# A change to a kernel

A Trainium2 kernel in raw Bass. Each change is traced through the code before it is run; then its result is given, and at the end why.

## The inputs

From the reference program:

~~~python
D_MODEL = 1024
BATCH = 1
SEQ = 128
DEPTH = 2
DEC_BATCH = 1
DEC_SEQ = 256
PAST_LEN = 128
GRID_W = 64
HEAD_DIM = 64
DIFF_HEADS = 4
GQA_HEADS = 8
GQA_KV_HEADS = 2
GQA_GROUP = GQA_HEADS // GQA_KV_HEADS
DIFF_WIDTH = DIFF_HEADS * 2 * HEAD_DIM
GQA_WIDTH = GQA_HEADS * HEAD_DIM
KV_WIDTH = GQA_KV_HEADS * HEAD_DIM
MIX_WIDTH = DIFF_WIDTH + GQA_WIDTH
IN_COLS = 3 * DIFF_WIDTH + GQA_WIDTH + 2 * KV_WIDTH
IN_SPLITS = (DIFF_WIDTH, 2 * DIFF_WIDTH, 3 * DIFF_WIDTH,
             3 * DIFF_WIDTH + GQA_WIDTH, 3 * DIFF_WIDTH + GQA_WIDTH + KV_WIDTH)
D_FF = 2816
N_EXPERTS = 8
TOP_K = 2
N_DENSE = (DEPTH + 1) // 2
N_MOE = DEPTH // 2
Q_BLOCK = 128
ROPE_THETA = 10000.0
EPS = 1e-6
DEEPNORM_ALPHA = (2 * DEPTH) ** 0.25
DEEPNORM_BETA = (8 * DEPTH) ** -0.25
kernel_name = "hybrid_diffusion_diffattn_gqa_moe_step"
~~~

The reference program's inputs, by name, type and shape:

~~~text
x_prompt: float32 [1, 128, 1024]
x_sample: float32 [1, 256, 1024]
cache_a_k: float32 [1, 2, 128, 4, 2, 64]
cache_a_v: float32 [1, 2, 128, 4, 128]
cache_b_k: float32 [1, 2, 128, 2, 64]
cache_b_v: float32 [1, 2, 128, 2, 64]
c: float32 [1, 1024]
c_ctx: float32 [1024]
w_ada: float32 [2, 1024, 6144]
b_ada: float32 [2, 6144]
w_in: float32 [2, 1024, 2304]
w_out: float32 [2, 1024, 1024]
diff_lambda: float32 [2, 4, 64]
diff_subln: float32 [2, 128]
qk_norm_gain: float32 [2, 2, 64]
ln_gain: float32 [2, 2, 1024]
ln_bias: float32 [2, 2, 1024]
w_ffn_gate: float32 [1, 1024, 2816]
w_ffn_up: float32 [1, 1024, 2816]
w_ffn_down: float32 [1, 2816, 1024]
w_router: float32 [1, 1024, 8]
w_moe_gate: float32 [1, 8, 1024, 2816]
w_moe_up: float32 [1, 8, 1024, 2816]
w_moe_down: float32 [1, 8, 2816, 1024]
~~~

## The kernel

This version passes the check below. Parts that the changes do not touch are left out, as marked.

~~~python
import math
from contextlib import ExitStack
import numpy as np
import concourse.bass as bass
from concourse import mybir
F32 = mybir.dt.float32
F32R = mybir.dt.float32r
I32 = mybir.dt.int32
ALU = mybir.AluOpType
ACT = mybir.ActivationFunctionType
AX = mybir.AxisListType.X
P = 128
D = 1024
KD = D // P
DEPTH = 2
NT = 3
HD = 64
DH, GH, GKV = 4, 8, 2
# ... lines 19 to 24 left out
FC = 256
NCH = F // FC
NE = 8
GRID_W = 64
EPS = 1e-6
ALPHA = (2 * DEPTH) ** 0.25
SCALE = HD ** -0.5
TOKENS = NT * P
# ... lines 33 to 42 left out
C_ID, C_UP, C_ONES = 0, 128, 256
# ... lines 44 to 50 left out
C_PART = C_IOTA + HALF_SLOTS
C_TURN = C_PART + 2
C_LEVEL = C_TURN + 3
C_ORDER = C_LEVEL + 11
C_END = C_ORDER + 3 * 8
SLOTS_PADDED = 1088
FS = 512
NSUPER = 6
RING = 11
# ... lines 60 to 63 left out
ROW_BANKS = [4, 5, 6, 7]
HALF_ORDER = [3, 4, 5, 0, 1, 2]
# ... lines 66 to 72 stand in the diff
    return [(GRANULES * turn + 6 * sc, sc, (turn + sc) % 2 if sc < NSUPER - 1 else turn)
            for turn in range(2) for sc in range(NSUPER)]
# ... lines 75 to 81 left out
def steps_of(blocks, paired):
    out = []
    for n, (at, sc, role) in enumerate(supers_of(paired)):
        mine = [b for b, block in enumerate(blocks) if block[3] == role]
        full = [b for b in mine if blocks[b][0] == 0]
        small = [b for b in mine if blocks[b][0]]
        halves = [[(n, at, sc, b, h) for b in full] for h in range(2 if sc < NSUPER - 1 else 1)]
        small = [(n, at, sc, b, 0) for b in small]
# ... lines 90 to 98 left out
def granule_of(pos):
    sc, q = divmod(pos, 6)
    kind = "gu" if q < (4 if sc < NSUPER - 1 else 2) else "d"
# ... lines 102 to 155 left out
def build(nc, x_prompt, x_sample, cache_a_k, cache_a_v, cache_b_k, cache_b_v, c, c_ctx, w_ada,
# ... lines 157 to 160 left out
    with ctx:
        def sb(name, shape, dt=F32):
            return ctx.enter_context(nc.sbuf_tensor(name, shape, dt))
# ... lines 164 to 167 left out
        def sem(name):
            return ctx.enter_context(nc.semaphore(name))
        gu_ring, gu_ring_parts = sb_two("gu_ring", [P, GU_SLOTS, KD * 512])
        d_ring, d_ring_parts = sb_two("d_ring", [P, D_SLOTS, 2 * D])
        cst = sb("cst", [P, C_END])
        x = sb("x", [P, NT, D])
        hT, hT_parts = sb_two("hT", [P, KD, TOKENS])
        qkv_flat, qkv_flat_parts = sb_two("qkv", [P, 8192])
# ... lines 176 to 182 stand in the diff
        ada_row = sb("ada_row", [P, 512])
        gate2_rows = sb("gate2_rows", [P, 2, 512])
# ... lines 185 to 187 left out
        bada = sb("bada", [P, 512])
# ... lines 189 to 211 left out
        pairs = sb("pairs", [P, 2, NT * NE * NE])
        pair, pair2 = pairs[:, 0, :], pairs[:, 1, :]
        place = sb("place", [P, NT, NE])
        chosen = sb("chosen", [P, NT, NE])
# ... lines 216 to 233 stand in the diff
        alone = sb("alone", [P, 2, NE])
        leads = sb("leads", [P, NE])
        table_f = sb("table_f", [P, 6, TABLE])
        sched = sb("sched", [P, 6 * TABLE], I32)
        squares = sb("squares", [P, 768])
# ... lines 239 to 254 left out
        ffn_in_hi = o_parts[:, :, :].rearrange("p i d -> p (i d)").rearrange("p (k t) -> p k t", k=KD)
# ... lines 256 to 274 stand in the diff
        ring = ([gu_ring[:, k // 2, 2048 * (k % 2):2048 * (k % 2) + 2048] for k in range(2 * GU_SLOTS)]
                + [d_ring[:, k, :] for k in range(D_SLOTS)] + [qkv_flat[:, 0:2048], qkv_flat[:, 2048:4096]])
# ... lines 277 to 282 stand in the diff
        cond_loaded = sem("cond_loaded")
# ... lines 284 to 341 left out
        sched_ready = sem("sched_ready")
        hTok_mm = sem("hTok_mm")
# ... lines 344 to 352 stand in the diff
        gather_dve = sem("gather_dve")
# ... lines 354 to 356 left out
        d_freed = sem("d_freed")
# ... lines 358 to 371 stand in the diff
        y_stored = sem("y_stored")
# ... lines 373 to 431 left out
        def expert_loop(eng, at_top, run):
            on = [eng.engine]
            name = f"experts_{eng.engine.name}"
            count = nc.alloc_registers(f"{name}_t", engines=on)
            nc.regs_mov(count, 0)
            nc.br(f"{name}_top", engines=on)
            ahead = []
            last = len(VARIANTS) - 1
            with nc.body(f"{name}_top", valid_engines=on):
                t = nc.snap(count, min_val=0, max_val=NE - 1)
                variant = eng.value_load(sched[0:1, bass.ds(t + T_KIND, 1)], min_val=0, max_val=last)
                def hint(lo, hi):
                    if lo == hi:
                        ahead.append(eng.mark_branch_hint_location())
                        return
                    mid = (lo + hi) // 2
                    with eng.If(variant < mid + 1):
                        hint(lo, mid)
                    with eng.If(variant > mid):
                        hint(mid + 1, hi)
                hint(0, last)
                at_top(t, variant)
                for k in range(last):
                    eng.br_eq(variant, k, on_true=f"{name}_size{k}", on_false=f"{name}_not{k}").branch_hint(ahead[k])
                    nc.switch_bb(f"{name}_not{k}")
                eng.br(f"{name}_size{last}").branch_hint(ahead[last])
            for k, (ng, tail, partner) in enumerate(VARIANTS):
                with nc.body(f"{name}_size{k}", valid_engines=on):
                    back = eng.mark_branch_hint_location()
                    top = NE - 2 if partner else NE - 1
                    run(nc.snap(count, min_val=0, max_val=top), ng, tail, partner)
                    nc.regs_alu(count, count, 2 if partner else 1, op=ALU.add)
                    eng.br_lt(count, NE, on_true=f"{name}_top", on_false=f"{name}_out{k}").branch_hint(back)
                    nc.switch_bb(f"{name}_out{k}")
                    eng.br(f"{name}_end")
            nc.switch_bb(f"{name}_end")
        block = ctx.enter_context(nc.Block())
        @block.sync
        def _(sp):
# ... lines 471 to 536 left out
            for i in range(NT):
                sp.wait_ge(out_ready[i], 1)
                dst = y_prompt[0] if i == 0 else y_sample[0][P * (i - 1):P * i, :]
                sp.dma_start(dst, x[:, i, :]).then_inc(y_stored, 16)
            sp.wait_ge(y_stored, 16 * NT)
        @block.gpsimd
        def _(pool):
# ... lines 544 to 550 left out
            def load_params(l):
# ... lines 552 to 560 left out
                for dst, s in src:
                    pool.dma_start(dst, s).then_inc(params_loaded, 16)
            def load_ln(l, which):
                dst = ln_rows(2 * l + which)
                pool.dma_start(dst[0], ln_gain[l, which].partition_broadcast(P)).then_inc(ln_loaded, 16)
                pool.dma_start(dst[1], ln_bias[l, which].partition_broadcast(P)).then_inc(ln_loaded, 16)
            pool.memset(cond[:, :, :], 0.0).then_inc(pads_cleared, 1)
            pool.memset(bada[:, :], 0.0).then_inc(pads_cleared, 1)
            pool.dma_start(cond_raw[:, 0, :], c_ctx.rearrange("(p k) -> p k", k=KD)).then_inc(cond_loaded, 16)
            pool.dma_start(cond_raw[:, 1, :], c[0].rearrange("(p k) -> p k", k=KD)).then_inc(cond_loaded, 16)
            pool.wait_ge(pads_cleared, 2)
            pool.dma_start(bada[0:12, :], b_ada[0].rearrange("(j n) -> j n", n=512)).then_inc(bada_loaded, 16)
            pool.dma_start(cst[:, :], consts).then_inc(first_loaded, 16)
# ... lines 574 to 576 left out
            for l in range(DEPTH):
# ... lines 578 to 584 left out
                pool.dma_start(new_a_v[0, l].rearrange("t h d -> t (h d)"), qkv[:, 0, AV:BQ]).then_inc(stored, 16)
                pool.dma_start(new_b_k[0, l].rearrange("t h d -> t (h d)"), qkv[:, 0, BK:BV]).then_inc(stored, 16)
                pool.dma_start(new_b_v[0, l].rearrange("t h d -> t (h d)"), qkv[:, 0, BV:COLS]).then_inc(stored, 16)
                rstds(3, 4)
                pool.wait_ge(oT_mm, 6 * l + 6)
                load_ln(l, 0)
                rstds(3, 1)
                pool.wait_ge(x_ready, 6 * l + 3)
                if l == 0:
                    pool.wait_ge(ada_mm, 12)
                    pool.dma_start(bada[0:12, :], b_ada[1].rearrange("(j n) -> j n", n=512)).then_inc(bada_loaded, 16)
                    pool.wait_ge(ada_expanded, 16)
                    load_ln(0, 1)
# ... lines 598 to 609 stand in the diff
                pool.tensor_tensor(rstd[:, i:i + 1], var_in[:, i:i + 1], neg_half[:, i:i + 1],
# ... lines 611 to 619 left out
        def _(act):
            def copy_ada_row(l, j):
                a = 12 * l + j
                act.wait_ge(ada_mm, a + 1)
                if j >= 10:
                    dst = gate2_rows[:, j - 10, :]
                    if l:
                        act.wait_ge(ada_expanded, 16)
                else:
                    dst = ada_row[:, :]
                    if a:
                        act.wait_ge(ada_expanded, 16 * l + ada_expands_before(j))
                act.activation(dst, ps[:, piece_bank(l, j), :], ACT.Copy).then_inc(ada_row_copied, 1)
            def split_proj_weight(l, h):
                k, value, _, hi = proj_half(l, h)
# ... lines 635 to 644 left out
                act.activation(hi, value, ACT.Copy).then_inc(weight_hi, 1)
            def split_ffn_weight(q):
                ch, part = divmod(q, 3)
                value, _, hi = ffn_part(q)
# ... lines 649 to 657 left out
                act.activation(hi, value, ACT.Copy).then_inc(weight_hi, 1)
            def copy_columns(j):
                act.wait_ge(ada_expanded, 16 + j + 1)
                act.activation(mod[:, j // 2, 4 * (j % 2):4 * (j % 2) + 4, :],
                               ps[:, piece_bank(1, j), 0:8].rearrange("p (k a) -> p k a", a=2), ACT.Identity,
                               bias=cst[:, C_ONES:C_ONES + 1] if j >= 2 else 0.0).then_inc(ada_exp_copied, 1)
# ... lines 664 to 756 left out
            for l in range(DEPTH):
# ... lines 758 to 791 left out
                for i in range(NT):
                    for hf in range(2):
                        act.wait_ge(oT_mm, 6 * l + 2 * i + hf + 1)
                        act.activation(proj_in_hi[:, 4 * hf:4 * hf + 4, P * i:P * i + P],
                                       ps[:, 2 * i + hf, :].rearrange("p (k t) -> p k t", k=4),
                                       ACT.Copy).then_inc(input_hi, 1)
# ... lines 798 to 824 left out
            for n, k in enumerate(HALF_ORDER):
                act.wait_ge(hTok_mm, n + 1)
                act.activation(h_hi[:, k // 2, 512 * (k % 2):512 * (k % 2) + 512], ps[:, 1 + k, :],
                               ACT.Copy).then_inc(hTok_hi, 1)
# ... lines 829 to 845 stand in the diff
                    act.wait_ge(gather_act, 4)
                    act.wait_ge(gather_dve, 4)
                    first_columns(slice(0, P))
# ... lines 849 to 864 stand in the diff
                blocks = blocks_of(ng, tail, partner)
                steps = steps_of(blocks, partner > 0)
                _, ends = ends_of(steps, blocks)
# ... lines 868 to 873 left out
                if w > P or partner:
# ... lines 875 to 879 left out
                    ins.then_inc(hTg_rest_act, turns)
# ... lines 881 to 884 left out
                def silu_step(k):
                    _, _, sc, b, _ = steps[k]
                    rows, f = step_shape(sc, blocks[b][0])
                    act.wait_ge(gu_mm, s0 + (k + 1))
                    act.activation(hid_e[0:rows, k % 2, 0:f], ps[0:rows, 6 + k % 2, 0:f], ACT.Silu).then_inc(
                        sil_ready, counted_to(k))
                def copy_turned(k):
                    _, _, sc, b, _ = steps[k]
                    _, n = step_shape(sc, blocks[b][0])
                    act.wait_ge(hidT_mm, s0 + (k + 1))
                    act.activation(hidT_e[:, k % 2, 0:n], ps[:, 6 + k % 2, 0:n], ACT.Copy).then_inc(
                        hidT_copied, counted_to(k))
                for k in range(len(steps) + 1):
                    if k:
                        copy_turned(k - 1)
                    if k < len(steps):
# ... lines 901 to 913 stand in the diff
                    elif kind == 2:
                        ins = act.activation(y_sb[0:64, b, 0:512], ps[0:64, bank, :], ACT.Copy)
                    else:
                        for c in range(2):
# ... lines 918 to 923 stand in the diff
                act.activation(x[:, i, :], x[:, i, :], ACT.Identity, bias=shift[:, i:i + 1],
                               scale=rstd[:, i:i + 1]).then_inc(normed, 1)
        @block.vector
        def _(dve):
            chain = [0]
            n_rstd = [0]
            def link(ins):
                chain[0] += 1
                ins.then_inc(dve_step, 1)
                dve.wait_ge(dve_step, chain[0])
# ... lines 934 to 938 left out
            def copy_expansion(l, k):
                dve.wait_ge(ada_expanded, 16 * l + k + 1)
                if k < 4 or 8 <= k < 12:
                    j = k if k < 4 else k - 2
                    s = j // 2 if j < 4 else j // 2 - 1
                    dst = mod[:, s, 4 * (j % 2):4 * (j % 2) + 4, :]
# ... lines 945 to 951 left out
            def weight_rest(value, lo, hi):
                n_weight[0] += 1
                dve.wait_ge(weight_hi, n_weight[0])
                dve.tensor_tensor(lo, value, hi.bitcast(F32), ALU.subtract).then_inc(weight_lo, 1)
            def input_rest(dst, value, hi):
                n_input[0] += 1
                dve.wait_ge(input_hi, n_input[0])
                dve.tensor_tensor(dst, value, hi.bitcast(F32), ALU.subtract).then_inc(input_lo, 1)
            def tile_rest(l, i):
                part = (slice(None), slice(None), slice(P * i, P * i + P))
# ... lines 962 to 1212 left out
            dve.tensor_tensor(expo[:, :, :], logit[:, :, :], top[:, :].unsqueeze(2).broadcast_to([P, NT, NE]),
                              ALU.subtract).then_inc(top_ready, 1)
            pr3 = pair[:, :].rearrange("p (i e f) -> p i e f", i=NT, e=NE)
            pr4 = pair2[:, :].rearrange("p (i e f) -> p i e f", i=NT, e=NE)
            for i in range(NT):
                other = logit[:, i, :].unsqueeze(1).broadcast_to([P, NE, NE])
                own = logit[:, i, :].unsqueeze(2).broadcast_to([P, NE, NE])
# ... lines 1220 to 1229 left out
            dve.tensor_scalar(chosen[:, :, :], place[:, :, :], 1.5, None, ALU.is_lt).then_inc(chosen_ready, 1)
# ... lines 1231 to 1237 left out
            def rows_rest(n):
                k = HALF_ORDER[n]
                dve.wait_ge(hTok_hi, n + 1)
                dve.tensor_tensor(h_lo[:, k // 2, 512 * (k % 2):512 * (k % 2) + 512], ps[:, 1 + k, :],
                                  h_hi[:, k // 2, 512 * (k % 2):512 * (k % 2) + 512].bitcast(F32),
                                  ALU.subtract).then_inc(hTok_lo, 1)
# ... lines 1244 to 1263 left out
            link(dve.tensor_tensor(slot_of[:, :, :], slot_of[:, :, :], chosen[:, :, :], ALU.mult))
# ... lines 1265 to 1276 stand in the diff
            for hf in range(2):
                iota = cst[:, C_IOTA:C_IOTA + HALF_SLOTS]
# ... lines 1279 to 1296 left out
            order_of = cst[:, C_ORDER + NE:C_ORDER + 2 * NE]
            odd_turn = cst[:, C_ORDER + 2 * NE:C_ORDER + 3 * NE]
            link(dve.tensor_scalar(groups[:, :], size[:, :], 2.5, None, ALU.is_gt))
# ... lines 1300 to 1334 stand in the diff
            dve.scalar_tensor_tensor(out=little, in0=size[:, :], scalar=1.5, in1=some, op0=ALU.is_lt, op1=ALU.mult)
            link(dve.scalar_tensor_tensor(out=large, in0=size[:, :], scalar=1.5, in1=some, op0=ALU.is_gt, op1=ALU.mult))
# ... lines 1337 to 1346 left out
            rest, rest_turn = alone[:, 0, :], alone[:, 1, :]
# ... lines 1348 to 1356 left out
            link(dve.scalar_tensor_tensor(out=rest_turn, in0=rest_turn, scalar=counted[:, 3:4], in1=rest, op0=ALU.add,
                                          op1=ALU.mult))
# ... lines 1359 to 1413 stand in the diff
                blocks = blocks_of(ng, tail, partner)
                steps = steps_of(blocks, partner > 0)
                _, ends = ends_of(steps, blocks)
# ... lines 1417 to 1422 left out
                if w > P or partner:
# ... lines 1424 to 1426 left out
                    if partner:
                        ins = dve.tensor_copy(hT[:, 4:8, w:w + wp], hT_all[:, 4:8, bass.ds(base1, wp)])
# ... lines 1429 to 1466 stand in the diff
                    count = 1 if n < len(blocks) - 1 else turns * HELD - len(blocks) + 1
# ... lines 1468 to 1472 left out
                    else:
                        for c in range(2, 4):
# ... lines 1475 to 1490 stand in the diff
                link(dve.bn_aggr(mv_end[:, i, :], stats[:, :, :]))
# ... lines 1492 to 1502 left out
            dve.wait_ge(folded, 2 * NT)
# ... lines 1504 to 1515 left out
        def _(pe):
# ... lines 1517 to 1814 left out
            def turn_back(k):
                i, hf = divmod(k, 2)
# ... lines 1817 to 1828 stand in the diff
            for i in range(NT):
# ... lines 1830 to 1834 left out
            for i in range(NT):
                ins = pe.matmul(ps[:, 0, 64:64 + NE], cst[:, C_ONES:C_ONES + P], chosen[:, i, :],
                                start=(i == 0), stop=(i == NT - 1))
            ins.then_inc(prefix_mm, 1)
# ... lines 1839 to 1845 stand in the diff
                    m = KD * hf + kc
                    if m >= 4:
                        pe.wait_ge(gather_dve if m % 2 else gather_act, (m - 4) // 2 + 1)
                    for n, i in enumerate((2, 0, 1)):
                        for part in (h_hi, h_lo):
                            if m == 0 and part is h_lo:
                                pe.wait_ge(hTok_lo, (3, 5, 6)[n])
                            ins = pe.matmul(ps[:, GATHER_BANKS[m % 4], 0:HALF_SLOTS], part[:, i, P * kc:P * kc + P],
# ... lines 1854 to 1876 stand in the diff
                blocks = blocks_of(ng, tail, partner)
# ... lines 1878 to 1880 left out
                def landed(pos):
# ... lines 1882 to 1892 left out
                def gate_up_of(k, half):
                    _, at, sc, b, h = steps[k]
                    kind, col, _, _ = blocks[b]
# ... lines 1896 to 1935 left out
                def down_of(k):
                    n_super, at, sc, b, h = steps[k]
                    kind, _, bank, _ = blocks[b]
# ... lines 1939 to 1968 left out
                    if sc == NSUPER - 1 and n_super < len(supers_of(partner > 0)) - 1 and ends_granule(k, 0):
                        ins.then_inc(y_mm, HELD)
                    if partner and k == max(ends):
                        ins.then_inc(y_mm, HELD)
                    elif k in ends and not partner:
                        ins.then_inc(y_mm, 1 if k < max(ends) else HELD - len(blocks) + 1)
                pe.wait_ge(hTg_act, t + 1)
                for k in range(len(steps) + 1):
# ... lines 1977 to 1981 left out
                    if k:
# ... lines 1983 to 2005 stand in the diff
        "b_ada", "w_in", "w_out", "diff_lambda", "diff_subln", "qk_norm_gain", "ln_gain", "ln_bias",
# ... lines 2007 to 2018 left out
        args.append(nc.dram_tensor(name, a.shape, mybir.dt.from_np(a.dtype), kind="ExternalInput").ap())
# ... lines 2020 to 2024 left out
~~~

## The check

Each version is built for the chip and then run in the instruction-level simulator with its race detector on. The run must end, and the outputs must be finite and agree with the reference within bounds. A version can fail by a data race, a semaphore race, a deadlock, NaN or inf, wrong values, a read of memory that it has not written, or a refusal by the build. The simulator fills memory that was never written with NaN and refuses most reads of bytes that still belong to an earlier tile.

## Change 1, to the kernel above

~~~diff
--- before.py
+++ after.py
@@ -66,7 +66,9 @@
 STEPS = 33
 HELD = 4
 TABLE = 10
-T_KIND, T_BASE, T_NEXT, T_HELD, T_EVEN, T_ODD = [TABLE * k for k in range(6)]
+T_KIND, T_BASE, T_NEXT, T_ROW, T_EVEN, T_ODD = [TABLE * k for k in range(6)]
+ROWS_MAX = 1248
+STORES = 96
 def supers_of(paired):
     if not paired:
         return [(6 * sc, sc, 0) for sc in range(NSUPER)]
@@ -176,7 +178,7 @@
         qkv = qkv_flat[:, 0:NT * COLS].rearrange("p (i d) -> p i d", i=NT)
         scratch, scratch_parts = sb_two("scratch", [P, 8704])
         cache_a = sb("cache_a", [P, 2, DW])
-        small = sb("small", [P, HELD * TOKENS])
+        small = sb("small", [P, 1152])
         cache_b = small[:, 0:2 * KVW].rearrange("p (a d) -> p a d", a=2)
         o, o_parts = sb_two("o", [P, NT, D])
         gate = sb("gate", [P, 2, D])
@@ -216,18 +218,19 @@
         gates = sb("gates", [P, NT, NE])
         gsum = sb("gsum", [P, NT])
         slot_of = sb("slot_of", [P, NT, NE])
-        where = sb("where", [P, NT, 4])
+        where = sb("where", [P, NT, 2])
         where2 = sb("where2", [P, NT, 2])
         size = sb("size", [P, NE])
         groups = sb("groups", [P, NE])
         base = sb("base", [P, NE])
-        turn = sb("turn", [P, NE])
-        limit = sb("limit", [P, NE])
-        held = sb("held", [P, NE])
-        stacked = sb("stacked", [P, 9, NE])
-        ordered = sb("ordered", [P, 9, NE + 2])
-        slot_col = stacked[:, 0:5, :]
-        slot_in_turn = ordered[:, 0:5, :]
+        stacked = sb("stacked", [P, 4, NE])
+        ordered = sb("ordered", [P, 4, NE + 2])
+        padded = sb("padded", [P, NE])
+        row_base = sb("row_base", [P, 2, NE])
+        row_of = sb("row_of", [P, NT, NE])
+        row_f = sb("row_f", [P, 2, NT])
+        row_gate = sb("row_gate", [P, 2, NT])
+        row_at = sb("row_at", [P, 2, NT], I32)
         wanted = sb("wanted", [P, 2, NE])
         ahead_of = sb("ahead_of", [P, 2, NE])
         counted = sb("counted", [P, 4])
@@ -256,19 +259,16 @@
         ln_par = o_flat[:, 0:2 * D].rearrange("p (a d) -> p a d", a=2)
         mixed = o_flat[:, 2 * D:3 * D]
         pick = o_parts[:, :, :].rearrange("p i d -> p (i d)")[:, 0:NT * SLOTS].rearrange("p (i t) -> p i t", i=NT)
-        y_acc = o
+        early_rows = o
         ln_par_first = [qkv_flat[:, 6144:7168], cache_a[:, :, :].rearrange("p a d -> p (a d)")]
         ln_par_dense = [qkv_flat[:, 6144:7168], gate2_rows[:, :, :].rearrange("p a d -> p (a d)")]
         ln_par_end = [cache_a[:, :, :].rearrange("p a d -> p (a d)"), gate2_rows[:, :, :].rearrange("p a d -> p (a d)")]
         pick_first = hT[:, :, :].rearrange("p k t -> p (k t)")[:, 0:NT * HALF_SLOTS].rearrange("p (i t) -> p i t", i=NT)
         mixed_end = hT[:, :, :].rearrange("p k t -> p (k t)")[:, 0:D]
-        where_rows = [bada[:, 0:TOKENS], ada_row[:, 0:TOKENS], squares[:, 0:TOKENS], squares[:, TOKENS:2 * TOKENS]]
-        diag = gate2_rows[:, 0, :].rearrange("p (s t) -> p s t", s=4)
-        pick_gT = small[:, :].rearrange("p (b t) -> p b t", b=HELD)
-        turned = small[:, 0:9 * NE * NE].rearrange("p (n a e) -> p n a e", n=9, a=NE)
-        compared = small[:, 9 * NE * NE:11 * NE * NE].rearrange("p (n a e) -> p n a e", n=2, a=NE)
-        in_turn = small[:, 11 * NE * NE:12 * NE * NE].rearrange("p (a e) -> p a e", a=NE)
-        pick_part = pairs[:, :, :].rearrange("p a n -> p (a n)")
+        turned = small[:, 0:4 * NE * NE].rearrange("p (n a e) -> p n a e", n=4, a=NE)
+        compared = small[:, 4 * NE * NE:6 * NE * NE].rearrange("p (n a e) -> p n a e", n=2, a=NE)
+        in_turn = small[:, 6 * NE * NE:7 * NE * NE].rearrange("p (a e) -> p a e", a=NE)
+        before = small[:, 7 * NE * NE:8 * NE * NE].rearrange("p (a e) -> p a e", a=NE)
         rope_a = o_flat[:, 0:512]
         rope_b = o_flat[:, 512:1024]
         ffn_w_hi = [qkv_flat_parts[:, 0:6144], scratch_parts[:, 0:6144]]
@@ -277,6 +277,8 @@
         h_hi = qkv_flat_parts[:, 0:NT * D].rearrange("p (i d) -> p i d", i=NT)
         h_lo = qkv_flat_parts[:, 4096:4096 + NT * D].rearrange("p (i d) -> p i d", i=NT)
         y_sb = qkv_flat[:, 4096:4096 + HELD * D].rearrange("p (b d) -> p b d", b=HELD)
+        late_rows = y_sb
+        y_rows = nc.dram_tensor("y_rows", (ROWS_MAX + 4 * P, D), F32, kind="Internal").ap()
         ps = ctx.enter_context(nc.psum_tensor("ps", [P, 8, 512], F32))
         ident = cst[:, C_ID:C_ID + P]
         first_loaded = sem("first_loaded")
@@ -344,9 +346,6 @@
         hTok_hi = sem("hTok_hi")
         hTok_lo = sem("hTok_lo")
         where_ready = sem("where_ready")
-        diag_ready = sem("diag_ready")
-        rows_mm = sem("rows_mm")
-        rows_copied = sem("rows_copied")
         pick_ready = sem("pick_ready")
         gather_mm = sem("gather_mm")
         gather_act = sem("gather_act")
@@ -358,14 +357,14 @@
         hTg_act = sem("hTg_act")
         hTg_rest_act = sem("hTg_rest_act")
         hTg_rest_dve = sem("hTg_rest_dve")
-        pick_part_ready = sem("pick_part_ready")
-        pick_gT_ready = sem("pick_gT_ready")
         y_mm = sem("y_mm")
         y_act = sem("y_act")
         y_dve = sem("y_dve")
-        spread_mm = sem("spread_mm")
-        spread_added = sem("spread_added")
         folded = sem("folded")
+        rows_out = sem("rows_out")
+        rows_placed = sem("rows_placed")
+        early_landed = [sem(f"early_landed{i}") for i in range(NT)]
+        late_landed = [sem(f"late_landed{i}") for i in range(NT)]
         shift_ready = sem("shift_ready")
         normed = sem("normed")
         gained_0 = sem("gained_0")
@@ -598,12 +597,17 @@
                     load_params(1)
                 else:
                     pool.wait_ge(gather_mm, 16)
-                    pool.memset(y_sb[:, :, :], 0.0).then_inc(spread_mm, 6)
-                    pool.memset(y_acc[:, :, :], 0.0).then_inc(spread_added, 7)
                 if l == 0:
                     rstds(3, 1)
                 else:
                     load_ln(1, 1)
+            pool.wait_ge(rows_placed, 1)
+            for when, dst, landed in ((0, early_rows, early_landed), (1, late_rows, late_landed)):
+                pool.wait_ge(rows_out, STORES * (NE + when))
+                for i in range(NT):
+                    pool.indirect_dma_start(dst[:, i, :], None, y_rows[:, :],
+                                            bass.IndirectOffsetOnAxis(ap=row_at[:, when, i:i + 1], axis=0)
+                                            ).then_inc(landed[i], 16)
             for i in range(NT):
                 n_rstd[0] += 1
                 pool.wait_ge(var_ready, n_rstd[0])
@@ -829,17 +833,8 @@
                 if n == 1:
                     act.wait_ge(top_ready, 1)
                     act.activation(expo[:, :, :], expo[:, :, :], ACT.Exp).then_inc(expo_ready, 1)
-            def diag_of(i):
-                if i:
-                    act.wait_ge(rows_mm, i)
-                for q in range(4):
-                    ins = act.activation(diag[:, q, :], ident, ACT.Identity, scale=where[:, i, q:q + 1])
-                ins.then_inc(diag_ready, 1)
             def first_columns(slots):
                 act.activation(hT[:, :, 0:P], hT_all[:, :, slots], ACT.Copy).then_inc(hTg_act, 1)
-            act.wait_ge(where_ready, 1)
-            diag_of(0)
-            diag_of(1)
             for m in range(0, 16, 2):
                 if m == 8:
                     act.wait_ge(pick_ready, 2)
@@ -849,16 +844,11 @@
                 act.wait_ge(gather_mm, m + 1)
                 act.activation(hT_all[:, m % KD, HALF_SLOTS * (m // KD):HALF_SLOTS * (m // KD) + HALF_SLOTS], ps[:, GATHER_BANKS[m % 4], 0:HALF_SLOTS],
                                ACT.Copy).then_inc(gather_act, 1)
-                if m == 2:
-                    diag_of(2)
-                if m == 4:
-                    act.wait_ge(rows_mm, NT)
-                    for q in range(4):
-                        act.activation(where_rows[q], ps[:, ROW_BANKS[q], 0:TOKENS], ACT.Copy).then_inc(rows_copied, 1)
             act.wait_ge(gather_act, 8)
             act.wait_ge(gather_dve, 8)
             act.wait_ge(slots_cleared, 1)
-            act.wait_ge(sched_ready, 1)
+            act.wait_ge(sched_ready, 1).then_inc(rows_out, STORES)
+            act.wait_ge(sched_ready, 1).then_inc(y_act, HELD)
             def expert(t, ng, tail, partner):
                 turns = 2 if partner else 1
                 s0 = t * STEPS + DENSE
@@ -901,13 +891,14 @@
                         silu_step(k)
                 base2 = act.value_load(sched[0:1, bass.ds(t + T_NEXT, 1)], min_val=0, max_val=SLOTS_PADDED - P)
                 act.activation(hT[:, :, 0:P], hT_all[:, :, bass.ds(base2, P)], ACT.Copy).then_inc(hTg_act, turns)
+                rows = [act.value_load(sched[0:1, bass.ds(t + (T_ROW + role), 1)], min_val=0, max_val=ROWS_MAX)
+                        for role in range(turns)]
                 y0 = t * HELD + HELD * (turns - 1)
+                act.wait_ge(rows_out, t * STORES + STORES)
                 for n, k in enumerate(sorted(ends)):
                     b = ends[k]
                     kind, _, bank, _ = blocks[b]
                     count = 1 if n < len(blocks) - 1 else turns * HELD - len(blocks) + 1
-                    if kind:
-                        act.wait_ge(pick_gT_ready, t * HELD + turns * HELD)
                     act.wait_ge(y_mm, y0 + (n + 1))
                     if kind == 0:
                         ins = act.activation(y_sb[:, b, 0:512], ps[:, bank, :], ACT.Copy)
@@ -918,6 +909,19 @@
                             ins = act.activation(y_sb[32 * c:32 * c + 32, b, 256 * c:256 * c + 256],
                                                  ps[32 * c:32 * c + 32, bank, 0:256], ACT.Copy)
                     ins.then_inc(y_act, count)
+                act.wait_ge(y_act, t * HELD + HELD * (turns + 1))
+                act.wait_ge(y_dve, t * HELD + HELD * (turns + 1))
+                left = STORES * turns
+                for b, (kind, _, _, role) in enumerate(blocks):
+                    tall = {0: P, 1: 32, 2: 64}[kind]
+                    row = rows[role] + (0 if role else P * b)
+                    wide = D * tall // P
+                    for c in range(P // tall):
+                        act.dma_start(y_rows[bass.ds(row, tall), wide * c:wide * c + wide],
+                                      y_sb[tall * c:tall * c + tall, b, wide * c:wide * c + wide]).then_inc(rows_out, 16)
+                        left -= 16
+                if left:
+                    act.wait_ge(y_act, t * HELD + HELD * (turns + 1)).then_inc(rows_out, left)
             expert_loop(act, lambda t, variant: None, expert)
             for i in range(NT):
                 act.wait_ge(shift_ready, i + 1)
@@ -1265,12 +1269,6 @@
             dve.tensor_reduce(where[:, :, 0:1].rearrange("p i a -> p (i a)"), slot_of[:, :, :], AX, ALU.add)
             link(dve.tensor_reduce(where[:, :, 1:2].rearrange("p i a -> p (i a)"), slot_of[:, :, :], AX, ALU.max))
             link(dve.tensor_tensor(where[:, :, 0:1], where[:, :, 0:1], where[:, :, 1:2], ALU.subtract))
-            is_last = pairs[:, 0, 0:NT * NE].rearrange("p (i e) -> p i e", i=NT)
-            link(dve.tensor_tensor(is_last, slot_of[:, :, :], where[:, :, 1:2].broadcast_to([P, NT, NE]), ALU.is_equal))
-            link(dve.tensor_tensor(is_last, is_last, gates[:, :, :], ALU.mult))
-            dve.tensor_reduce(where[:, :, 3:4].rearrange("p i a -> p (i a)"), is_last, AX, ALU.add)
-            link(dve.tensor_tensor(gates[:, :, :], gates[:, :, :], is_last, ALU.subtract))
-            dve.tensor_reduce(where[:, :, 2:3].rearrange("p i a -> p (i a)"), gates[:, :, :], AX, ALU.add)
             dve.tensor_scalar(where[:, :, 0:2], where[:, :, 0:2], -1.0, None, ALU.add).then_inc(where_ready, 1)
             dve.wait_ge(where_ready, 1)
             dve.wait_ge(hTok_mm, 6)
@@ -1300,35 +1298,19 @@
             for g in range(2, 4):
                 link(dve.scalar_tensor_tensor(out=groups[:, :], in0=size[:, :], scalar=4 * g - 1.5, in1=groups[:, :],
                                               op0=ALU.is_gt, op1=ALU.add))
-            link(dve.scalar_tensor_tensor(out=limit[:, :], in0=size[:, :], scalar=32.0, in1=base[:, :],
-                                          op0=ALU.mult, op1=ALU.add))
             link(dve.scalar_tensor_tensor(out=size[:, :], in0=groups[:, :], scalar=-4.0, in1=size[:, :],
                                           op0=ALU.mult, op1=ALU.add))
             link(dve.tensor_scalar(size[:, :], size[:, :], 0.0, -1.0, ALU.max, ALU.add))
-            link(dve.scalar_tensor_tensor(out=held[:, :], in0=size[:, :], scalar=-0.5, in1=groups[:, :],
-                                          op0=ALU.is_gt, op1=ALU.add))
+            link(dve.scalar_tensor_tensor(out=padded[:, :], in0=groups[:, :], scalar=4.0, in1=size[:, :],
+                                          op0=ALU.mult, op1=ALU.add))
+            link(dve.tensor_scalar(padded[:, :], padded[:, :], 32.0, 32.0, ALU.mult, ALU.add))
             link(dve.scalar_tensor_tensor(out=size[:, :], in0=groups[:, :], scalar=3.0, in1=size[:, :],
                                           op0=ALU.mult, op1=ALU.add))
-            dve.tensor_copy(stacked[:, 5, :], base[:, :])
-            dve.tensor_copy(stacked[:, 6, :], size[:, :])
-            dve.tensor_copy(stacked[:, 7, :], held[:, :])
-            dve.tensor_copy(stacked[:, 8, :], order_of)
+            dve.tensor_copy(stacked[:, 0, :], base[:, :])
+            dve.tensor_copy(stacked[:, 2, :], size[:, :])
+            dve.tensor_copy(stacked[:, 3, :], order_of)
             dve.memset(ordered[:, :, :], 0.0)
             dve.memset(table_f[:, :, :], 0.0)
-            for b in range(3):
-                ins = dve.tensor_scalar(slot_col[:, b, :], base[:, :], cst[:, C_TURN:C_TURN + 1], float(P * b), ALU.add,
-                                        ALU.add)
-            link(ins)
-            own = pairs[:, 0, 0:3 * NE].rearrange("p (b e) -> p b e", b=3)
-            link(dve.tensor_tensor(own, slot_col[:, 0:3, :], limit[:, :].unsqueeze(1).broadcast_to([P, 3, NE]), ALU.is_lt))
-            link(dve.scalar_tensor_tensor(out=slot_col[:, 0:3, :], in0=slot_col[:, 0:3, :], scalar=1.0, in1=own,
-                                          op0=ALU.add, op1=ALU.mult))
-            link(dve.tensor_scalar(slot_col[:, 0:3, :], slot_col[:, 0:3, :], -1.0, None, ALU.add))
-            link(dve.scalar_tensor_tensor(out=turn[:, :], in0=groups[:, :], scalar=float(P), in1=base[:, :],
-                                          op0=ALU.mult, op1=ALU.add))
-            for b in range(2):
-                ins = dve.tensor_scalar(slot_col[:, 3 + b, :], turn[:, :], cst[:, C_TURN + 2 - b:C_TURN + 3 - b], None, ALU.add)
-            link(ins)
             dve.memset(hT_all[:, :, SLOTS:SLOTS_PADDED], 0.0).then_inc(slots_cleared, 1)
             gathered(5)
             large, little = wanted[:, 0, :], wanted[:, 1, :]
@@ -1359,55 +1341,64 @@
             gathered(9)
             link(dve.tensor_tensor(little, little, ahead_of[:, 1, :], ALU.add))
             link(dve.tensor_tensor(rest_turn, rest_turn, little, ALU.add))
-            link(dve.tensor_tensor(in_turn, rest_turn.unsqueeze(1).broadcast_to([P, NE, NE]),
-                                   order_of.unsqueeze(2).broadcast_to([P, NE, NE]), ALU.is_equal))
-            link(dve.tensor_tensor(turned, stacked[:, :, :].unsqueeze(2).broadcast_to([P, 9, NE, NE]),
-                                   in_turn.unsqueeze(1).broadcast_to([P, 9, NE, NE]), ALU.mult))
+            dve.tensor_tensor(in_turn, rest_turn.unsqueeze(1).broadcast_to([P, NE, NE]),
+                              order_of.unsqueeze(2).broadcast_to([P, NE, NE]), ALU.is_equal)
+            link(dve.tensor_tensor(before, rest_turn.unsqueeze(1).broadcast_to([P, NE, NE]),
+                                   rest_turn.unsqueeze(2).broadcast_to([P, NE, NE]), ALU.is_lt))
+            link(dve.tensor_tensor(before, before, padded[:, :].unsqueeze(1).broadcast_to([P, NE, NE]), ALU.mult))
+            link(dve.tensor_reduce(stacked[:, 1, :], before, AX, ALU.add))
+            link(dve.tensor_tensor(turned, stacked[:, :, :].unsqueeze(2).broadcast_to([P, 4, NE, NE]),
+                                   in_turn.unsqueeze(1).broadcast_to([P, 4, NE, NE]), ALU.mult))
             gathered(11)
             dve.tensor_scalar(leads[:, :], odd_turn, counted[:, 3:4], None, ALU.is_lt)
             link(dve.tensor_reduce(ordered[:, :, 0:NE], turned, AX, ALU.add))
-            base_t, kind_t, held_t, expert_t = [ordered[:, q, :] for q in range(5, 9)]
-            kind_f, base_f, next_f, held_f, even_f, odd_f = [table_f[:, q, :] for q in range(6)]
+            base_t, row_t, kind_t, expert_t = [ordered[:, q, :] for q in range(4)]
+            kind_f, base_f, next_f, rows_f, even_f, odd_f = [table_f[:, q, :] for q in range(6)]
             dve.tensor_tensor(kind_f[:, 0:NE], kind_t[:, 0:NE], kind_t[:, 1:NE + 1], ALU.add)
             dve.tensor_tensor(next_f[:, 0:NE], base_t[:, 2:NE + 2], base_t[:, 1:NE + 1], ALU.subtract)
             dve.tensor_tensor(odd_f[:, 0:NE], expert_t[:, 1:NE + 1], expert_t[:, 0:NE], ALU.subtract)
             dve.tensor_copy(base_f[:, 0:NE], base_t[:, 0:NE])
             dve.tensor_copy(even_f[:, 0:NE], expert_t[:, 0:NE])
-            link(dve.tensor_tensor(ahead_of[:, 0, :], held_t[:, 1:NE + 1], leads[:, :], ALU.mult))
+            link(dve.tensor_copy(rows_f[:, 0:NE], row_t[:, 0:NE]))
             gathered(13)
             link(dve.scalar_tensor_tensor(out=kind_f[:, 0:NE], in0=kind_f[:, 0:NE], scalar=5.0, in1=leads[:, :],
                                           op0=ALU.add, op1=ALU.mult))
             dve.tensor_tensor(kind_f[:, 0:NE], kind_f[:, 0:NE], kind_t[:, 0:NE], ALU.add)
-            link(dve.tensor_tensor(ahead_of[:, 0, :], ahead_of[:, 0, :], held_t[:, 0:NE], ALU.add))
             dve.tensor_tensor(next_f[:, 0:NE], next_f[:, 0:NE], leads[:, :], ALU.mult)
-            dve.tensor_tensor(ahead_of[:, 1, 0:NE - 1], ahead_of[:, 0, 0:NE - 1], ahead_of[:, 0, 1:NE], ALU.subtract)
             link(dve.tensor_tensor(alone[:, 0, :], odd_f[:, 0:NE], leads[:, :], ALU.mult))
             dve.tensor_tensor(next_f[:, 0:NE], next_f[:, 0:NE], base_t[:, 1:NE + 1], ALU.add)
-            dve.tensor_tensor(ahead_of[:, 1, 0:NE - 1], ahead_of[:, 1, 0:NE - 1], leads[:, 0:NE - 1], ALU.mult)
             link(dve.tensor_tensor(odd_f[:, 0:NE], expert_t[:, 0:NE], alone[:, 0, :], ALU.add))
-            dve.tensor_copy(held_f[:, 1:2], ahead_of[:, 0, 0:1])
-            dve.tensor_tensor(held_f[:, 2:NE + 1], ahead_of[:, 0, 1:NE], ahead_of[:, 1, 0:NE - 1], ALU.add)
             link(dve.tensor_tensor(odd_f[:, 1:NE], odd_f[:, 1:NE], alone[:, 0, 0:NE - 1], ALU.subtract))
             dve.tensor_copy(sched[:, :], table_f[:, :, :].rearrange("p a n -> p (a n)")).then_inc(sched_ready, 1)
             gathered(15)
+            link(dve.tensor_tensor(row_base[:, 0, :], stacked[:, 1, :], base[:, :], ALU.subtract))
+            link(dve.tensor_tensor(row_of[:, :, :], slot_of[:, :, :],
+                                   row_base[:, 0, :].unsqueeze(1).broadcast_to([P, NT, NE]), ALU.add))
+            link(dve.tensor_tensor(row_of[:, :, :], row_of[:, :, :], chosen[:, :, :], ALU.mult))
+            dve.tensor_reduce(row_f[:, 0, :], row_of[:, :, :], AX, ALU.add)
+            link(dve.tensor_reduce(row_f[:, 1, :], row_of[:, :, :], AX, ALU.max))
+            is_last = pairs[:, 0, 0:NT * NE].rearrange("p (i e) -> p i e", i=NT)
+            dve.tensor_tensor(row_f[:, 0, :], row_f[:, 0, :], row_f[:, 1, :], ALU.subtract)
+            link(dve.tensor_tensor(is_last, row_of[:, :, :], row_f[:, 1, :].unsqueeze(2).broadcast_to([P, NT, NE]),
+                                   ALU.is_equal))
+            link(dve.tensor_tensor(is_last, is_last, gates[:, :, :], ALU.mult))
+            dve.tensor_reduce(row_gate[:, 1, :], is_last, AX, ALU.add)
+            link(dve.tensor_tensor(gates[:, :, :], gates[:, :, :], is_last, ALU.subtract))
+            dve.tensor_reduce(row_gate[:, 0, :], gates[:, :, :], AX, ALU.add)
+            link(dve.tensor_scalar(row_f[:, :, :], row_f[:, :, :], -1.0, None, ALU.add))
+            dve.tensor_copy(row_at[:, :, :], row_f[:, :, :]).then_inc(rows_placed, 1)
             dve.wait_ge(slots_cleared, 1)
             dve.wait_ge(gather_dve, 8)
             dve.wait_ge(gather_act, 8)
-            dve.wait_ge(rows_copied, 4)
-            dve.wait_ge(sched_ready, 1)
-            def add_spread(t):
-                dve.wait_ge(spread_added, t * 6 + 1)
-                for k in range(6):
-                    dve.wait_ge(spread_mm, t * 6 + (k + 1))
-                    ya = y_acc[:, k // 2, 512 * (k % 2):512 * (k % 2) + 512]
-                    dve.tensor_tensor(ya, ya, ps[:, k, :], ALU.add).then_inc(spread_added, 1)
+            dve.wait_ge(sched_ready, 1).then_inc(y_dve, HELD)
+            dve.wait_ge(rows_placed, 1)
             def fold(i):
-                dve.wait_ge(spread_added, 6 * NE + 1)
-                dve.tensor_tensor(y_acc[:, i, :], y_acc[:, i, :], gate[:, min(i, 1), :], ALU.mult).then_inc(folded, 1)
+                dve.wait_ge(early_landed[i], 16)
+                dve.scalar_tensor_tensor(out=early_rows[:, i, :], in0=early_rows[:, i, :], scalar=row_gate[:, 0, i:i + 1],
+                                         in1=gate[:, min(i, 1), :], op0=ALU.mult, op1=ALU.mult).then_inc(folded, 1)
                 dve.wait_ge(folded, 2 * i + 1)
-                dve.scalar_tensor_tensor(out=x[:, i, :], in0=x[:, i, :], scalar=ALPHA, in1=y_acc[:, i, :],
+                dve.scalar_tensor_tensor(out=x[:, i, :], in0=x[:, i, :], scalar=ALPHA, in1=early_rows[:, i, :],
                                          op0=ALU.mult, op1=ALU.add).then_inc(folded, 1)
-            dve.wait_ge(spread_added, 7)
             def expert(t, ng, tail, partner):
                 turns = 2 if partner else 1
                 s0 = t * STEPS + DENSE
@@ -1429,38 +1420,17 @@
                     ins.then_inc(hTg_rest_dve, turns)
                 else:
                     dve.wait_ge(gu_mm, s0).then_inc(hTg_rest_dve, 1)
-                for b, (kind, _, _, _) in enumerate(blocks):
-                    if kind:
-                        dve.memset(y_sb[:, b, :], 0.0)
-                if partner:
-                    dve.wait_ge(spread_added, t * 6 + 7).then_inc(spread_added, 6)
-                def gates_of(b):
-                    kind, _, _, role = blocks[b]
-                    col = slot_in_turn[:, 2 + kind if kind else b, bass.ds(t + role, 1)]
-                    out = pick_gT[:, b, :]
-                    g0 = t * HELD
-                    dve.scalar_tensor_tensor(out=out, in0=where_rows[0], scalar=col, in1=where_rows[2],
-                                             op0=ALU.is_equal, op1=ALU.mult)
-                    if b:
-                        dve.wait_ge(pick_gT_ready, g0 + b)
-                    dve.scalar_tensor_tensor(out=pick_part, in0=where_rows[1], scalar=col, in1=where_rows[3],
-                                             op0=ALU.is_equal, op1=ALU.mult).then_inc(
-                                                 pick_part_ready, 1 if b < len(blocks) - 1 else turns * HELD - b)
-                    dve.wait_ge(pick_part_ready, g0 + (b + 1))
-                    dve.tensor_tensor(out, out, pick_part, ALU.add).then_inc(
-                        pick_gT_ready, 1 if b < len(blocks) - 1 else turns * HELD - b)
                 for k, (_, _, sc, b, _) in enumerate(steps):
                     rows, f = step_shape(sc, blocks[b][0])
                     dve.wait_ge(sil_ready, s0 + (k + 1))
                     dve.tensor_tensor(hid_e[0:rows, k % 2, 0:f], hid_e[0:rows, k % 2, 0:f],
                                       ps[0:rows, 6 + k % 2, f:2 * f], ALU.mult).then_inc(
                                           hid_ready, 1 if k < len(steps) - 1 else 1 + turns * STEPS - len(steps))
-                    if 1 <= k <= len(blocks):
-                        gates_of(k - 1)
                     if 3 <= k <= 5 and not partner:
                         with dve.If(t == NE - 1):
                             fold(k - 3)
                 y0 = t * HELD + HELD * (turns - 1)
+                dve.wait_ge(rows_out, t * STORES + STORES)
                 for n, k in enumerate(sorted(ends)):
                     b = ends[k]
                     kind, _, bank, _ = blocks[b]
@@ -1475,16 +1445,14 @@
                             ins = dve.tensor_copy(y_sb[32 * c:32 * c + 32, b, 256 * c:256 * c + 256],
                                                   ps[32 * c:32 * c + 32, bank, 0:256])
                     ins.then_inc(y_dve, count)
-            def at_top(t, variant):
-                with dve.If(t > 0):
-                    add_spread(t)
-            expert_loop(dve, at_top, expert)
+            expert_loop(dve, lambda t, variant: None, expert)
             def last_rows(i):
-                dve.wait_ge(spread_mm, 6 * NE + 2 * i + 2)
-                link(dve.tensor_tensor(y_acc[:, i, :].rearrange("p (a n) -> p a n", a=2), ps[:, 2 * i:2 * i + 2, :],
-                                       gate[:, min(i, 1), :].rearrange("p (a n) -> p a n", a=2), ALU.mult))
+                dve.wait_ge(late_landed[i], 16)
+                link(dve.scalar_tensor_tensor(out=late_rows[:, i, :], in0=late_rows[:, i, :],
+                                              scalar=row_gate[:, 1, i:i + 1], in1=gate[:, min(i, 1), :],
+                                              op0=ALU.mult, op1=ALU.mult))
             def variance(i):
-                link(dve.tensor_tensor(x[:, i, :], x[:, i, :], y_acc[:, i, :], ALU.add))
+                link(dve.tensor_tensor(x[:, i, :], x[:, i, :], late_rows[:, i, :], ALU.add))
                 for a in range(2):
                     ins = dve.bn_stats(stats[:, a, :], x[:, i, 512 * a:512 * a + 512])
                 link(ins)
@@ -1817,12 +1785,6 @@
                 for m in range(4):
                     ins = pe.transpose(ps[:, 1 + k, P * m:P * m + P], hT[:, 4 * hf + m, P * i:P * i + P], ident)
                 ins.then_inc(hTok_mm, 1)
-            def rows_of(i):
-                pe.wait_ge(diag_ready, i + 1)
-                for q in range(4):
-                    ins = pe.matmul(ps[:, ROW_BANKS[q], P * i:P * i + P], cst[:, C_ONES:C_ONES + P], diag[:, q, :],
-                                    start=True, stop=True)
-                ins.then_inc(rows_mm, 1)
             for k in HALF_ORDER[:3]:
                 turn_back(k)
             pe.wait_ge(chosen_ready, 1)
@@ -1839,7 +1801,6 @@
             for k in HALF_ORDER[3:]:
                 turn_back(k)
             pe.wait_ge(hTok_lo, 3)
-            rows_of(0)
             for hf in range(2):
                 pe.wait_ge(pick_ready, hf + 1)
                 for kc in range(KD):
@@ -1854,23 +1815,7 @@
                                             pick[:, i, HALF_SLOTS * hf:HALF_SLOTS * hf + HALF_SLOTS],
                                             start=(n == 0 and part is h_hi), stop=(n == 2 and part is h_lo))
                     ins.then_inc(gather_mm, 1)
-                    if m in (1, 3):
-                        rows_of(1 + m // 2)
-            pe.wait_ge(rows_copied, 4)
             pe.wait_ge(sched_ready, 1)
-            def spread(t):
-                held_by = pe.value_load(sched[0:1, bass.ds(t + T_HELD, 1)], min_val=1, max_val=HELD)
-                pe.wait_ge(pick_gT_ready, t * HELD)
-                pe.wait_ge(y_act, t * HELD)
-                pe.wait_ge(y_dve, t * HELD)
-                for nb in range(1, HELD + 1):
-                    with pe.If(held_by == nb):
-                        for q in range(6):
-                            i, n = divmod(q, 2)
-                            for b in range(nb):
-                                ins = pe.matmul(ps[:, q, :], pick_gT[:, b, P * i:P * i + P],
-                                                y_sb[:, b, 512 * n:512 * n + 512], start=(b == 0), stop=(b == nb - 1))
-                            ins.then_inc(spread_mm, 1)
             def expert(t, ng, tail, partner):
                 turns = 2 if partner else 1
                 s0 = t * STEPS + DENSE
@@ -1983,23 +1928,14 @@
                         turn_of(k - 1)
                     if k < len(steps):
                         gate_up_of(k, 1)
-                    if k == 0 and ng == 0:
-                        with pe.If(t > 0):
-                            spread(t)
                     if k:
                         if k == 1:
                             pe.wait_ge(gather_act, 8)
                             pe.wait_ge(gather_dve, 8)
-                            pe.wait_ge(spread_added, t * 6 + 7)
+                            pe.wait_ge(y_act, t * HELD + HELD)
+                            pe.wait_ge(y_dve, t * HELD + HELD)
                         down_of(k - 1)
-                    if k == 3 and partner:
-                        pe.wait_ge(spread_mm, t * 6 + 6).then_inc(spread_mm, 6)
-            def at_top(t, variant):
-                with pe.If(t > 0):
-                    with pe.If(variant > 1):
-                        spread(t)
-            expert_loop(pe, at_top, expert)
-            spread(NE)
+            expert_loop(pe, lambda t, variant: None, expert)
 QT_AFTER = [range(0, 0), range(0, 2), range(2, 5), range(5, 11), range(11, 14)]
 EXPAND_OF = {4: [4, 5], 5: [6, 7], 6: [8], 7: [9], 8: [10], 9: [11], 10: [], 11: []}
 _INS = ["x_prompt", "x_sample", "cache_a_k", "cache_a_v", "cache_b_k", "cache_b_v", "c", "c_ctx", "w_ada",
~~~

### Trace

1. The diff in order.
- Constants: T_HELD becomes T_ROW at the same offset. ROWS_MAX=1248 and STORES=96 are new.
- `small` goes from 1536 to 1152 columns. `where` narrows to 2. `stacked`/`ordered` go to 4 rows. `padded`, `row_*` and DRAM `y_rows` (1760 rows) are new.
- `y_acc` becomes `early_rows` (o) and `late_rows` is y_sb. The diag/spread/pick_gT semaphores go. `rows_out`, `rows_placed`, `early_landed[3]` and `late_landed[3]` arrive.
- Pool: memsets go, six indirect gathers arrive.
- ACT: diag work goes. Initial increments of `rows_out` and `y_act`, and stores to y_rows, are added.
- DVE: the row table and row indices are added, the spread is removed, and fold/last_rows are rewritten.
- PE: rows_of and spread go, and `y_act`/`y_dve` waits appear at k==1.

2. Padded sizes, with `size` in 32-row units. Size 1: groups 0, size 0, padded 0*32+32=32. Size 2: 64. Size 3 or 4: groups 1, size -4g gives -1 or 0, max 0, then -1; padded (4-1)*32+32=128. Size 5: groups 1, size 0, padded 160. Size 10: groups 2, size 1, padded 320. Size 12: groups 3, padded 384. These equal the rows stored: 128 per full block plus 32 or 64 for the tail.

3. Row starts. `before[a,e]` is (rest_turn[e] < rest_turn[a])*padded[e]. The first operand is `unsqueeze(1)`, indexed by e, the second `unsqueeze(2)`, indexed by a. Its sum over e is the prefix for expert a, in stacked[:,1]. `in_turn` has no link of its own, but the linked `before` follows it on the FIFO engine before `turned` reads `in_turn`. Views of small: turned 0:256, compared 256:384, in_turn 384:448, before 448:512, all disjoint and below 1152. Other users of `small` beyond cache_b are not printed.

4. Is the unpacking aligned? stacked holds base, row, size, order; `base_t, row_t, kind_t, expert_t` reads the same order. rows_f lands at table row 3, where T_ROW points. For a pair, `t + (T_ROW + role)` picks the partner's row at t+1. Aligned.

5. Token rows. slot_of is slot+1 where chosen (the old `-1.0` line confirms it). row_of = (slot_of + row - base)*chosen, so sum minus max is the smaller row+1 and max the larger. -1.0 is applied, then a cast to I32. is_last*gates goes to row_gate[:,1] and the remainder to row_gate[:,0], matching early = 0, late = 1. Each producer is covered by a link before its consumer: row_f[0]'s reduce precedes the linked row_f[1] reduce, and row_gate[1]'s reduce precedes the linked subtract on gates.

6. Bounds. Padding wastes at most 63 rows per expert, so the total is at most 768+8*63=1272, and a start lies below that less the expert's own rows. At row max 1248, b=3 and 128 rows: 1248+384+128=1760, the exact height. Inside.

7. Store shapes. Kind 1: tall 32, wide 256, c=0..3, source y_sb[32c:32c+32, b, 256c:...], the regions ACT and DVE copy from PSUM. Kind 2: tall 64, wide 512, c=0,1; ACT's half is printed, DVE's is not. Unwritten y_sb parts are never stored, so the removed memset is not needed. Six single stores at most (two full plus a 32-row tail), 96 = STORES, left 0. A pair with two full and two 32-row tails has 10 stores, 160 of 192. No negative `left` follows from the kind formula, which gives no tail at groups 3.

8. y_act/y_dve. Start 4. At t=0 PE's k==1 wait is 4, met. Expert 0 single adds 4, giving 8; ACT's store wait is 0+4*2=8. A pair adds 8; its wait is t*4+12, right. At t=7: the PE wait is 32, the store wait 36. The PE wait guards the first down matmul against copies of the previous expert's banks, replacing spread_added. Gather banks are covered by gather_act/gather_dve 8 there. Gate/up banks 6 and 7 lost the rows_copied wait, but its reader (the where_rows copy) is gone. Hidden rows once in bank 6 were drained by hTok_lo 3.

9. rows_out. Start 96. ACT and DVE wait 96t+96 before overwriting y_sb. That value needs every earlier store, since each expert's total is exactly 96*turns; `left` fires early but cannot substitute for a missing 16. At t=0 the wait is 96, met. At t=7 it is 768, and the end is 864. Late gathers wait 864: all stores have read y_sb and landed. Overwriting y_sb is safe.

10. Does the early gather at 768 hold? With single experts at t=6 and t=7, 768 needs all of t=6. With a pair at t=6 the count starts at 672 and `left` alone could lift it by 96 before stores land. Can a pair be last? Fold is emitted only under `not partner` with t == NE-1, so a last pair would leave the printed fold unrun while `dve.wait_ge(folded, 2 * NT)` follows. The schedule evidently ends on a single turn; the lines bounding the pair count are not printed.

11. Early gather beside t=7 stores: both touch y_rows. The smaller row belongs to an earlier turn and never lies in turn 7's rows, since starts rise with turn. Bytes are disjoint. A detector that counted the whole `y_rows[:, :]` as read would object; the printed lines do not settle that.

12. The early gather writes o. pick in o is last read by gather matmuls, and Pool waited gather_mm 16. The final ln parameters sit in cache_a/gate2_rows by the ln_par_end view. y_sb overlaps h_lo (4096:7168); ACT and DVE wait gather_act and gather_dve 8, which follow the matmuls.

13. Deadlock? DVE's fold at t=7, k=3 waits early_landed, which needs rows_placed (before the loop) and t=6 stores. ACT issues those at the end of expert 6, whose y_dve DVE has already given. No cycle. Each landed semaphore has one DMA of 16, so no count is shared. last_rows waits late_landed and links before variance.

14. Legality. Indirect DMA is on Pool, plain stores on ACT, neither touches PSUM. scalar_tensor_tensor uses a [P,1] fp32 scalar in SBUF. ACT gains a few registers per body, pressure not computable here. Semaphores: seven removed, eight added.

15. Nothing printed breaks. The riskiest access is the early gather during turn 7's stores, ordered for the needed rows by `pool.wait_ge(rows_out, STORES * (NE + when))`. Remaining risks are a coarse race check there and a last-turn pair. A pass is forecast.

Verdict before the run: it passes the check (chance of passing: 72 in 100).

### Result

The version failed with a data race.

~~~text
RaceCondition: Single-core race (core 0)
READ(qkv_parts) without proper synchronization with prior op WRITE(qkv_parts) which is Activation instruction #463, but this READ is only synchronized with Activation instructions through #462.
Prior Instruction I-2026 : ACT Activation wait:S[hTok_mm]>=4 out=[dt.float32r@qkv_parts_set:[[8192, 128], [1, 512]]] in=[dt.float32@ps_set+512:[[4096, 128], [1, 512]], 0, 1, 0] func=ActivationFunctionType.Copy  update:S[hTok_hi]++1
Current Instruction I-17257 :  PE Matmult out=[dt.float32@ps_set:[[4096, 128], [1, 496]]] in=[dt.float32r@o_parts_set:[[3072, 128], [1, 496]], dt.float32r@qkv_parts_set:[[8192, 128], [1, 128]]] start_tensor_calc=False stop_tensor_calc=False tile_size=(128, 128) tile_position=(0, 0) 
~~~

## Trying a fix

The message pairs a PE gather matmul that reads `h_hi` at offset 0 (tile 0, `kc` 0) with ACT instruction #463, which waits `hTok_mm` 4, so n=3 and k=0 in `HALF_ORDER`. PE is ordered only through #462, the copy for n=2. PE waits `hTok_lo` 3, then reads tile 2. At `m == 0` the waits 5 and 6 stand before `h_lo`, after `h_hi` of tiles 0 and 1 has been read. Those `h_hi` reads need counts 4 and 6. The removed `rows_of(0)` waited for `diag_ready` 1, which ACT gave after all six copies; its removal set this off. The wait must precede `h_hi`. Since DVE raises `hTok_lo` only after the matching `hTok_hi`, moving the existing wait covers both parts, and tile 1's same slip.

~~~diff
--- before.py
+++ after.py
@@ -1810,5 +1810,5 @@
                     for n, i in enumerate((2, 0, 1)):
                         for part in (h_hi, h_lo):
-                            if m == 0 and part is h_lo:
+                            if m == 0 and part is h_hi:
                                 pe.wait_ge(hTok_lo, (3, 5, 6)[n])
                             ins = pe.matmul(ps[:, GATHER_BANKS[m % 4], 0:HALF_SLOTS], part[:, i, P * kc:P * kc + P],
~~~

Counts 3, 5 and 6 now stand before the first read of either part of tiles 2, 0 and 1, and later `m` follow in order. PE gives no increment between the old and new places of the wait, so no deadlock is added. The larger risk was hidden until now: the early indirect gather names all of `y_rows` while turn 7's stores may run, and the unprinted schedule could also matter. Chance of passing: 64 in 100.

The patched version passed the check.

The run confirms that the moved wait closes the reported race, and that the early gather beside turn 7's stores drew no objection; the patched version was not run on a chip. The patch cures the fault. It gives up one overlap: the first `h_hi` matmuls of tiles 0 and 1 now also wait for DVE's `hTok_lo` subtractions, although `hTok_hi` would have been enough. `pe.wait_ge(hTok_lo, 3)` still stands earlier, so tile 2 gains no order. The calls of `rows_rest` stand in lines left out, so it is not printed that the counts of `hTok_lo` rise in the order of `HALF_ORDER`; the passing run agrees with it.

## Why change 1 failed

A wait orders only the reads that PE issues after it. Before the change, `pe.wait_ge(diag_ready, i + 1)` protected these lines: the Trainium skill describes ScalarE as strict FIFO, so `diag_of(0)` completed behind all the copies.

The skill says engines run independently unless a semaphore orders them, so a chip could multiply a stale `h_hi`. No run shows how often it would.

The trace in hindsight. No step listed the waits that left with `rows_of(0)`. Step 1 says only "rows_of and spread go". Step 8 asked what `hTok_lo` 3 means for bank 6, which is right, but never asked it for the `h_hi` data of tiles 0 and 1.

The printed `dve.wait_ge(hTok_mm, 6)` ahead of the pick work counts PE transposes and not ACT copies, so it gave no cover.

Step 15's "Nothing printed breaks" is false. Step 10's "evidently" is an assumption that no printed line proves. Step 6's bound holds: totals are multiples of 32, hence at most 1248.

To carry over. When a change deletes a block that waits on another engine, list every earlier instruction of that engine which the wait also covered, and check that each later access that depends on one of them is still ordered after it by a wait that remains. Where one wait sits behind a condition such as `part is h_lo`, check the reads issued before it.
